# Finer-grained start-up of the first projection: loads, high/low weight splits and x transposes reordered, with one subtraction moved to the GpSimd engine

A Trainium2 kernel in raw Bass, reviewed for correctness before it was run.

## The reference

~~~python
import math
import jax, jax.numpy as jnp
from jax import lax
import numpy as np
D_MODEL = 1024
BATCH = 1
SEQ = 256
DEPTH = 2
CHUNK = 64
Q_BLOCK = 128
HEAD_DIM = 64
A_HEADS = 8
A_KV_HEADS = 2
A_WINDOW = 128
A_WINDOW_CHUNKS = A_WINDOW // CHUNK
B_HEADS = 8
FORGET_BIAS_INIT = 2.0
C_HEADS = D_MODEL // (2 * HEAD_DIM)
A_Q = A_HEADS * HEAD_DIM
A_KV = A_KV_HEADS * HEAD_DIM
B_W = B_HEADS * HEAD_DIM
EVEN_IN = A_Q + 2 * A_KV + 3 * B_W + B_HEADS
EVEN_MIX = A_Q + B_W
C_QK = 2 * C_HEADS * HEAD_DIM
C_V = C_HEADS * 2 * HEAD_DIM
ODD_IN = 2 * C_QK + C_V
D_FF = 2816
N_EXPERTS = 8
TOP_K = 2
D_FF_EXPERT = 3584
MOE_BLOCK = 256
N_EVEN = (DEPTH + 1) // 2
N_ODD = DEPTH // 2
ALPHA = (2.0 * DEPTH) ** 0.25
BETA = (8.0 * DEPTH) ** -0.25
LN_EPS = 1e-5
RMS_EPS = 1e-5
NEG_INF = -1e30
kernel_name = "hybrid_swa_fox_diffattn_moe_deepnorm"
def layer_norm(x, g, b):
    xf = x.astype(jnp.float32)
    mu = jnp.mean(xf, axis=-1, keepdims=True)
    var = jnp.mean(jnp.square(xf - mu), axis=-1, keepdims=True)
    return ((xf - mu) * lax.rsqrt(var + LN_EPS) * g + b).astype(x.dtype)
def alibi_slopes(n):
    return jnp.asarray(2.0 ** (-8.0 * np.arange(1, n + 1) / n), dtype=jnp.float32)
def swiglu(x, w_gate, w_up, w_down):
    return jnp.dot(jax.nn.silu(jnp.dot(x, w_gate)) * jnp.dot(x, w_up), w_down)
def sliding_window_sink_attention(q, k, v, sinks, slopes):
    bsz, seq, n_heads, dh = q.shape
    n_kv = k.shape[2]
    grp = n_heads // n_kv
    n_chunks = seq // CHUNK
    lead = (A_WINDOW_CHUNKS - 1) * CHUNK
    band = A_WINDOW_CHUNKS * CHUNK
    qc = q.reshape(bsz, n_chunks, CHUNK, n_kv, grp, dh)
    pad = ((0, 0), (lead, 0), (0, 0), (0, 0))
    kc = jnp.pad(k, pad).reshape(bsz, n_chunks + A_WINDOW_CHUNKS - 1, CHUNK, n_kv, dh)
    vc = jnp.pad(v, pad).reshape(bsz, n_chunks + A_WINDOW_CHUNKS - 1, CHUNK, n_kv, dh)
    kb = jnp.concatenate([kc[:, j:j + n_chunks] for j in range(A_WINDOW_CHUNKS)], axis=2)
    vb = jnp.concatenate([vc[:, j:j + n_chunks] for j in range(A_WINDOW_CHUNKS)], axis=2)
    s = jnp.einsum('bcikgd,bcjkd->bckgij', qc, kb).astype(jnp.float32) * (dh ** -0.5)
    qi = jnp.arange(CHUNK)[:, None]
    kj = jnp.arange(band)[None, :]
    dist = jnp.abs(qi - kj + lead).astype(jnp.float32)
    s = s - slopes.reshape(n_kv, grp, 1, 1) * dist
    key_pos = jnp.arange(n_chunks)[:, None] * CHUNK + jnp.arange(band)[None, :] - lead
    valid = (key_pos >= 0)[None, :, None, None, None, :]
    s = jnp.where(valid, s, NEG_INF)
    sink = sinks.astype(jnp.float32).reshape(1, 1, n_kv, grp, 1, 1)
    m = jnp.maximum(jnp.max(s, axis=-1, keepdims=True), sink)
    p = jnp.exp(s - m)
    probs = p / (jnp.sum(p, axis=-1, keepdims=True) + jnp.exp(sink - m))
    o = jnp.einsum('bckgij,bcjkd->bcikgd', probs.astype(v.dtype), vb)
    return o.reshape(bsz, seq, n_heads * dh)
def forgetting_attention(q, k, v, log_f):
    bsz, seq, n_heads, dh = q.shape
    cum = jnp.cumsum(log_f.astype(jnp.float32), axis=1).transpose(0, 2, 1)
    outs = []
    for blk in range(seq // Q_BLOCK):
        lo, hi = blk * Q_BLOCK, (blk + 1) * Q_BLOCK
        s = jnp.einsum('bihd,bjhd->bhij', q[:, lo:hi], k[:, :hi]).astype(jnp.float32) * (dh ** -0.5)
        s = s + cum[:, :, lo:hi, None] - cum[:, :, None, :hi]
        causal = jnp.arange(lo, hi)[:, None] >= jnp.arange(hi)[None, :]
        s = jnp.where(causal, s, NEG_INF)
        p = jax.nn.softmax(s, axis=-1)
        outs.append(jnp.einsum('bhij,bjhd->bihd', p.astype(v.dtype), v[:, :hi]))
    return jnp.concatenate(outs, axis=1).reshape(bsz, seq, n_heads * dh)
def differential_attention(q, k, v, lam, slopes):
    bsz, seq, _, n_heads, dh = q.shape
    outs = []
    for blk in range(seq // Q_BLOCK):
        lo, hi = blk * Q_BLOCK, (blk + 1) * Q_BLOCK
        s = jnp.einsum('biphd,bjphd->bphij', q[:, lo:hi], k[:, :hi]).astype(jnp.float32) * (dh ** -0.5)
        tpos = jnp.arange(lo, hi)[:, None]
        spos = jnp.arange(hi)[None, :]
        dist = jnp.abs(tpos - spos).astype(jnp.float32)
        s = s - slopes[:, None, None] * dist
        mask = (spos // CHUNK) <= (tpos // CHUNK)
        s = jnp.where(mask, s, NEG_INF)
        p = jax.nn.softmax(s, axis=-1)
        a = p[:, 0] - lam * p[:, 1]
        outs.append(jnp.einsum('bhij,bjhd->bihd', a.astype(v.dtype), v[:, :hi]))
    return jnp.concatenate(outs, axis=1)
def even_mixer(x, w_in, b_forget, sinks, w_out):
    bsz, seq, _ = x.shape
    h = jnp.dot(x, w_in)
    cuts = [A_Q, A_Q + A_KV, A_Q + 2 * A_KV, A_Q + 2 * A_KV + B_W,
            A_Q + 2 * A_KV + 2 * B_W, A_Q + 2 * A_KV + 3 * B_W]
    qa, ka, va, qb, kb, vb, fb = jnp.split(h, cuts, axis=-1)
    qa = qa.reshape(bsz, seq, A_HEADS, HEAD_DIM)
    ka = ka.reshape(bsz, seq, A_KV_HEADS, HEAD_DIM)
    va = va.reshape(bsz, seq, A_KV_HEADS, HEAD_DIM)
    qb = qb.reshape(bsz, seq, B_HEADS, HEAD_DIM)
    kb = kb.reshape(bsz, seq, B_HEADS, HEAD_DIM)
    vb = vb.reshape(bsz, seq, B_HEADS, HEAD_DIM)
    log_f = jax.nn.log_sigmoid((fb + b_forget).astype(jnp.float32))
    oa = sliding_window_sink_attention(qa, ka, va, sinks, alibi_slopes(A_HEADS))
    ob = forgetting_attention(qb, kb, vb, log_f)
    return jnp.dot(jnp.concatenate([oa, ob], axis=-1), w_out)
def odd_mixer(x, w_in, lq1, lk1, lq2, lk2, subln_g, w_out, lambda_init):
    bsz, seq, _ = x.shape
    h = jnp.dot(x, w_in)
    q, k, v = jnp.split(h, [C_QK, 2 * C_QK], axis=-1)
    q = q.reshape(bsz, seq, 2, C_HEADS, HEAD_DIM)
    k = k.reshape(bsz, seq, 2, C_HEADS, HEAD_DIM)
    v = v.reshape(bsz, seq, C_HEADS, 2 * HEAD_DIM)
    lam = (jnp.exp(jnp.sum(lq1.astype(jnp.float32) * lk1.astype(jnp.float32)))
           - jnp.exp(jnp.sum(lq2.astype(jnp.float32) * lk2.astype(jnp.float32))) + lambda_init)
    o = differential_attention(q, k, v, lam, alibi_slopes(C_HEADS)).astype(jnp.float32)
    o = o * lax.rsqrt(jnp.mean(jnp.square(o), axis=-1, keepdims=True) + RMS_EPS)
    o = (o * subln_g * (1.0 - lambda_init)).astype(x.dtype)
    return jnp.dot(o.reshape(bsz, seq, C_HEADS * 2 * HEAD_DIM), w_out)
def moe_swiglu(x, w_router, w_gate, w_up, w_down):
    bsz, seq, d = x.shape
    xt = x.reshape(-1, d)
    n_tok = xt.shape[0]
    n_assign = n_tok * TOP_K
    logits = jnp.dot(xt, w_router).astype(jnp.float32)
    top_logit, top_e = lax.top_k(logits, TOP_K)
    gate = jax.nn.softmax(top_logit, axis=-1)
    flat_e = top_e.reshape(-1).astype(jnp.int32)
    flat_tok = jnp.arange(n_assign, dtype=jnp.int32) // TOP_K
    order = jnp.argsort(flat_e)
    sorted_e = flat_e[order]
    sorted_tok = flat_tok[order]
    sorted_gate = gate.reshape(-1)[order]
    counts = jnp.bincount(flat_e, length=N_EXPERTS).astype(jnp.int32)
    padded_counts = ((counts + MOE_BLOCK - 1) // MOE_BLOCK) * MOE_BLOCK
    padded_end = jnp.cumsum(padded_counts)
    padded_start = padded_end - padded_counts
    start = jnp.cumsum(counts) - counts
    rank = jnp.arange(n_assign, dtype=jnp.int32) - start[sorted_e]
    dest = padded_start[sorted_e] + rank
    n_rows = n_assign + N_EXPERTS * MOE_BLOCK
    n_blocks = n_rows // MOE_BLOCK
    row_tok = jnp.zeros((n_rows,), jnp.int32).at[dest].set(sorted_tok)
    row_w = jnp.zeros((n_rows,), jnp.float32).at[dest].set(sorted_gate)
    block_e = jnp.minimum(
        jnp.searchsorted(padded_end, jnp.arange(n_blocks, dtype=jnp.int32) * MOE_BLOCK, side='right'),
        N_EXPERTS - 1).astype(jnp.int32)
    x_rows = xt[row_tok].reshape(n_blocks, MOE_BLOCK, d)
    def expert_block(args):
        xb, e = args
        return swiglu(xb, w_gate[e], w_up[e], w_down[e])
    y_rows = lax.map(expert_block, (x_rows, block_e)).reshape(n_rows, d)
    y_rows = y_rows * row_w[:, None].astype(y_rows.dtype)
    out = jax.ops.segment_sum(y_rows, row_tok, num_segments=n_tok)
    return out.reshape(bsz, seq, d)
def setup_inputs(seed: int = 0) -> dict:
    key = jax.random.key(seed)
    ks = iter(jax.random.split(key, 32))
    def nrm(shape, scale):
        return scale * jax.random.normal(next(ks), shape, jnp.float32)
    D = D_MODEL
    return {
        "x": nrm((BATCH, SEQ, D), 1.0),
        "e_w_in": nrm((N_EVEN, D, EVEN_IN), D ** -0.5),
        "e_b_forget": FORGET_BIAS_INIT + nrm((N_EVEN, B_HEADS), 0.1),
        "e_sinks": nrm((N_EVEN, A_HEADS), 0.5),
        "e_w_out": nrm((N_EVEN, EVEN_MIX, D), BETA * EVEN_MIX ** -0.5),
        "e_ln1_g": 1.0 + nrm((N_EVEN, D), 0.02),
        "e_ln1_b": nrm((N_EVEN, D), 0.02),
        "e_w_gate": nrm((N_EVEN, D, D_FF), D ** -0.5),
        "e_w_up": nrm((N_EVEN, D, D_FF), D ** -0.5),
        "e_w_down": nrm((N_EVEN, D_FF, D), BETA * D_FF ** -0.5),
        "e_ln2_g": 1.0 + nrm((N_EVEN, D), 0.02),
        "e_ln2_b": nrm((N_EVEN, D), 0.02),
        "o_w_in": nrm((N_ODD, D, ODD_IN), D ** -0.5),
        "o_lambda_q1": nrm((N_ODD, HEAD_DIM), 0.1),
        "o_lambda_k1": nrm((N_ODD, HEAD_DIM), 0.1),
        "o_lambda_q2": nrm((N_ODD, HEAD_DIM), 0.1),
        "o_lambda_k2": nrm((N_ODD, HEAD_DIM), 0.1),
        "o_subln_g": 1.0 + nrm((N_ODD, 2 * HEAD_DIM), 0.02),
        "o_w_out": nrm((N_ODD, C_V, D), BETA * C_V ** -0.5),
        "o_ln1_g": 1.0 + nrm((N_ODD, D), 0.02),
        "o_ln1_b": nrm((N_ODD, D), 0.02),
        "o_w_router": nrm((N_ODD, D, N_EXPERTS), D ** -0.5),
        "o_w_gate": nrm((N_ODD, N_EXPERTS, D, D_FF_EXPERT), D ** -0.5),
        "o_w_up": nrm((N_ODD, N_EXPERTS, D, D_FF_EXPERT), D ** -0.5),
        "o_w_down": nrm((N_ODD, N_EXPERTS, D_FF_EXPERT, D), BETA * D_FF_EXPERT ** -0.5),
        "o_ln2_g": 1.0 + nrm((N_ODD, D), 0.02),
        "o_ln2_b": nrm((N_ODD, D), 0.02),
    }
def reference(x, e_w_in, e_b_forget, e_sinks, e_w_out, e_ln1_g, e_ln1_b,
              e_w_gate, e_w_up, e_w_down, e_ln2_g, e_ln2_b,
              o_w_in, o_lambda_q1, o_lambda_k1, o_lambda_q2, o_lambda_k2, o_subln_g,
              o_w_out, o_ln1_g, o_ln1_b, o_w_router, o_w_gate, o_w_up, o_w_down,
              o_ln2_g, o_ln2_b):
    for layer in range(DEPTH):
        if layer % 2 == 0:
            i = layer // 2
            mix = even_mixer(x, e_w_in[i], e_b_forget[i], e_sinks[i], e_w_out[i])
            x = layer_norm(ALPHA * x + mix, e_ln1_g[i], e_ln1_b[i])
            ffn = swiglu(x, e_w_gate[i], e_w_up[i], e_w_down[i])
            x = layer_norm(ALPHA * x + ffn, e_ln2_g[i], e_ln2_b[i])
        else:
            i = layer // 2
            lambda_init = 0.8 - 0.6 * math.exp(-0.3 * layer)
            mix = odd_mixer(x, o_w_in[i], o_lambda_q1[i], o_lambda_k1[i], o_lambda_q2[i],
                            o_lambda_k2[i], o_subln_g[i], o_w_out[i], lambda_init)
            x = layer_norm(ALPHA * x + mix, o_ln1_g[i], o_ln1_b[i])
            ffn = moe_swiglu(x, o_w_router[i], o_w_gate[i], o_w_up[i], o_w_down[i])
            x = layer_norm(ALPHA * x + ffn, o_ln2_g[i], o_ln2_b[i])
    return x
_drawn_inputs = setup_inputs
def setup_inputs(seed=0):
    import zlib
    import numpy as np
    out = dict(_drawn_inputs(seed))
    spreads = {}
    factors = {'e_b_forget': 64.0,
     'e_sinks': 8.0,
     'o_lambda_q1': 3.264,
     'o_lambda_k1': 5.007,
     'o_lambda_q2': 3.233,
     'o_lambda_k2': 4.407,
     'o_subln_g': 7.521,
     'o_ln2_g': 7.793,
     'o_ln2_b': 7.844}
    for name, (base, spread) in spreads.items():
        noise = np.random.default_rng([zlib.crc32(name.encode()), seed]).standard_normal(out[name].shape)
        drawn = base * np.exp(spread * noise) if base else spread * noise
        out[name] = __import__('jax').numpy.asarray(drawn.astype(out[name].dtype))
    for name, factor in factors.items():
        out[name] = (out[name] * factor).astype(out[name].dtype)
    return out
~~~

## The kernel before

This version passed the check below.

Parts that the change does not touch are left out, as marked.

~~~python
from contextlib import ExitStack
import numpy as np
import concourse.bass as bass
from concourse import mybir
ALU = mybir.AluOpType
ACT = mybir.ActivationFunctionType
AX_X = mybir.AxisListType.X
F32 = mybir.dt.float32
F32R = mybir.dt.float32r
I32 = mybir.dt.int32
P = 128
D = 1024
TOK = 256
TB = TOK // P
KT = D // P
CHUNK = 64
DH = 64
HEADS = 8
A_Q, A_KV, B_W = 512, 128, 512
D_FF = 2816
N_EXP = 8
D_FFE = 3584
ALPHA = 4.0 ** 0.25
EPS = 1e-5
LAMBDA_INIT = 0.8 - 0.6 * float(np.exp(-0.3))
BIG = 3.0e38
UNIT = 2048
FC = D_FF // 256
EC = D_FFE // 512
U_IN_E, U_OUT, U_FFN, U_IN_O = 10, 4, 3 * FC, 12
K_OUT_E = U_IN_E
K_FFN = K_OUT_E + U_OUT
K_IN_O = K_FFN + U_FFN
K_OUT_O = K_IN_O + U_IN_O
N_DENSE = K_OUT_O + U_OUT
PER_EXP = 6 * EC
SPLIT_AHEAD = 3
N_MOE = N_EXP * PER_EXP
N_PASS1 = N_MOE + SPLIT_AHEAD
DENSE_SLOTS = 7
SLOTS = 14
assert N_DENSE % DENSE_SLOTS == 0 and PER_EXP % SLOTS == 0
assert N_DENSE % SPLIT_AHEAD == 0 and PER_EXP % SPLIT_AHEAD == 0
FFN_ORDER = []
for _c in range(FC):
    FFN_ORDER += [("gate", _c), ("up", _c)] + ([("down", _c - 1)] if _c else [])
FFN_ORDER.append(("down", FC - 1))
EXP_ORDER = []
for _c in range(EC):
    EXP_ORDER += [("gate", _c, 0), ("gate", _c, 1), ("up", _c, 0), ("up", _c, 1)]
    if _c:
        EXP_ORDER += [("down", _c - 1, 0), ("down", _c - 1, 1)]
EXP_ORDER += [("down", EC - 1, 0), ("down", EC - 1, 1)]
C_ID, C_TRI, C_QS, C_IOTA, C_REV, C_TOK, C_ROW, C_END = 0, 128, 384, 388, 516, 524, 526, 534
BIAS_W = 384
B_A, B_B, B_C, B_END = 0, 384, 768, 1152
GROUPS = [("A", 0, 0), ("A", 1, 0), ("B", 0, 0), ("B", 1, 0),
          ("C", 0, 0), ("C", 1, 0), ("C", 0, 1), ("C", 1, 1)]
TR_BEFORE = [0]
for _kind, _qblk, _map in GROUPS:
    TR_BEFORE.append(TR_BEFORE[-1] + (2 * (_qblk + 1) if _kind != "C" or _map == 1 else 0))
WARM_START, WARM_FIRST, WARM_NORM = 9, 4, 12
WARM_ROUTE = 2
WARM_TURN = 4
def hidden_after(what, c):
    if what == "up" and c in (0, FC - 1):
        return c
    if what == "down" and c + 1 < FC - 1:
        return c + 1
    return None
def slope(h):
    return 2.0 ** (-(h + 1))
def dense_slot(k):
    if k < N_DENSE:
        return k % DENSE_SLOTS, k // DENSE_SLOTS + 1
    return moe_slot(k - N_DENSE)
def moe_slot(m):
    s = (m + DENSE_SLOTS) % SLOTS
    return s, (N_DENSE // DENSE_SLOTS if s < DENSE_SLOTS else 0) + m // SLOTS + 1
LAST_SLOT = moe_slot(N_MOE - SLOTS)[0]
TAIL_BANKS = (7, 4, 0, 2)
PICK_AT = (26, 29, 32, 35)
ROWS_AT = (0, 2, 4, 6, 8, 10, 12)
def trunk(nc, x_in, w_dense, w_moe, cst, bias_cst, vec_rows, sinks, b_forget, lam_rows, subln, w_router, out):
    with ExitStack() as ctx:
        def sb(name, shape, dt=F32):
            return ctx.enter_context(nc.sbuf_tensor(name, shape, dt))
        def sem(name):
            return ctx.enter_context(nc.semaphore(name))
# ... lines 90 to 121 left out
        cum_rows = nc.dram_tensor("cum_rows", (8, TOK), F32, kind="Internal").ap()
        pick_row = mx[:, 0, 0:2 * TB].bitcast(I32)
        pick_gate = rec[:, 0, 0:2 * TB]
        y_rows = nc.dram_tensor("y_rows", (N_EXP * P, D), F32, kind="Internal").ap()
        x_slots = nc.dram_tensor("x_slots", (N_EXP * P, D), F32, kind="Internal").ap()
        x_to = sb("x_to", [P, 2 * TB], I32)
        x_rows = nc.dram_tensor("x_rows", (TOK, D), F32, kind="Internal").ap()
# ... lines 129 to 138 left out
        S = [extra[:, 6144 + 2048 * i:8192 + 2048 * i].rearrange("p (h n) -> p h n", h=8) for i in range(2)]
# ... lines 140 to 142 left out
        PT = 2 * PT2 + [None, None, PT2[0], PT2[1]]
        PROB = 2 * S + [S[0], extra[:, 12288:14336].rearrange("p (h n) -> p h n", h=8), S[1], S[1]]
# ... lines 145 to 165 left out
        def expert_hidden(c, f):
            if c < EC - 1:
                return hth[:, f * P:(f + 1) * P], htl[:, f * P:(f + 1) * P]
            return xth[:, f, P:TOK], xtl[:, f, P:TOK]
        def expert_hidden_all(c):
            if c < EC - 1:
                return [t[:, :].rearrange("p (k n) -> p k n", k=4) for t in (hth, htl)]
            return [t[:, 0:4, P:TOK] for t in (xth, xtl)]
        def part_bank(q):
            return ps[(2, 3, 5, 6)[q]]
        def out_bank(nn):
            return ps[5 + nn][:, :].rearrange("p (k n) -> p k n", k=4)
        rt = [spare[:, 16 * i:16 * i + 16].rearrange("p (t n) -> p t n", t=TB) for i in range(16)]
        r1 = [spare[:, 256 + 2 * i:258 + 2 * i] for i in range(9)]
        ident = con[:, C_ID:C_ID + 128]
        tri = con[:, C_TRI:C_TRI + 128]
        ones = con[:, C_TRI + 128:C_TRI + 256]
        iota = con[:, C_IOTA:C_IOTA + 128]
        revidx = con[:, C_REV:C_REV + 8]
        ps = [ctx.enter_context(nc.psum_tensor(f"ps{i}", [P, 512], F32)) for i in range(8)]
        loaded = [sem(f"loaded{i}") for i in range(SLOTS)]
        first_in = sem("first_half_unit_in")
        first_hi = sem("first_half_unit_hi_ready")
        first_lo = sem("first_half_unit_lo_ready")
        c_in = sem("consts_in")
        x_here = [sem(f"x_block{tb}_in") for tb in range(TB)]
        small_in = sem("small_rows_in")
        tables_in = sem("bias_and_router_in")
        gb_in = sem("gain_bias_in")
        hi_rdy = sem("hi_ready")
        lo_rdy = sem("lo_ready")
        w_used = sem("w_used")
        src_rdy = sem("src_ready")
        x_half = sem("x_first_half_ready")
        y_left = sem("branch_sum_left_halves_ready")
        xt_ps = sem("xt_in_psum")
        xth_rdy = sem("xth_ready")
        xtl_rdy = sem("xtl_ready")
        in_ev = sem("proj_evacuated")
# ... lines 205 to 283 left out
        OUT_BANKS = [(0,), (1,), (2,), (3,), None, None, (0, 1), (2, 3)]
# ... lines 285 to 292 left out
        BETWEEN = [{4: [("scores", 0, 4)], 5: [("turn", 0, 0), ("scores", 1, 0)],
# ... lines 294 to 300 left out
        VALUE_ORDER = (0, 1, 2, 3, 6, 7)
        SCORE_ORDER = (0, 2, 1, 3, 4, 6, 5, 7)
        def score_at(h):
            return ps[2 * (h % 2) + h // 4], (h // 2 % 2) * 256
        def unit(t, j):
            return t[:, j % SPLIT_AHEAD, :]
        def as_cols(t, j):
            return unit(t, j).rearrange("p (k n) -> p k n", k=KT)
        def as_rows(t, j):
            return unit(t, j).rearrange("p (k n) -> p k n", k=2)
        def as_half(t, j):
            return unit(t, j).rearrange("p (k n) -> p k n", k=4)
        def yb(tb, n):
            return ps[4 + 2 * tb + n]
        block = ctx.enter_context(nc.Block())
        @block.sync
        def _(sp):
            def load(src, s):
                sp.dma_start(raw[:, s * UNIT:(s + 1) * UNIT], src).then_inc(loaded[s], 16)
            for tb in range(TB):
                sp.dma_start(x[:, tb, :], x_in[0, tb * P:(tb + 1) * P, :]).then_inc(x_here[tb], 16)
            sp.dma_start(raw[:, 0:UNIT // 2], w_dense[0][:, 0:UNIT // 2]).then_inc(first_in, 16)
            sp.dma_start(raw[:, UNIT // 2:UNIT], w_dense[0][:, UNIT // 2:UNIT]).then_inc(loaded[0], 16)
            for k in range(1, N_DENSE):
                if k >= DENSE_SLOTS:
                    sp.wait_ge(lo_rdy, k - DENSE_SLOTS + 1)
                load(w_dense[k], dense_slot(k)[0])
            for m in range(SLOTS):
                if m < DENSE_SLOTS - 1:
                    sp.wait_ge(o_ps, 6)
                elif m == DENSE_SLOTS - 1:
                    for tb in range(TB):
                        sp.wait_ge(src_rdy, 7 + tb)
                        sp.dma_start(x_rows[tb * P:(tb + 1) * P, :], x[:, tb, :]).then_inc(xr_out, 16)
                else:
                    sp.wait_ge(lo_rdy, N_DENSE + m - 2 * DENSE_SLOTS + 1)
                load(w_moe[m], moe_slot(m)[0])
            with sp.Fori(0, N_EXP - 1) as e:
                for j in range(PER_EXP):
                    if j == 4:
                        sp.wait_ge(ye_rdy, e * 2 + 1)
                        sp.dma_start(y_rows[bass.ds(e * P, P), :], y).then_inc(y_out, 16)
                    sp.wait_ge(lo_rdy, e * PER_EXP + (N_DENSE + j + 1))
                    load(w_moe[e * PER_EXP + (SLOTS + j)], moe_slot(SLOTS + j)[0])
            for m in range(SLOTS + (N_EXP - 1) * PER_EXP, N_MOE):
                if m == SLOTS + (N_EXP - 1) * PER_EXP + 4:
                    sp.wait_ge(ye_rdy, (N_EXP - 1) * 2 + 1)
                    sp.dma_start(y_rows[(N_EXP - 1) * P:N_EXP * P, :], y).then_inc(y_out, 16)
                sp.wait_ge(lo_rdy, N_DENSE + m - SLOTS + 1)
                load(w_moe[m], moe_slot(m)[0])
            def store(n):
                for tb in range(TB):
                    for c, done, before in ((slice(0, 512), x_half, 6), (slice(512, D), src_rdy, 8)):
                        sp.wait_ge(done, before + 2 * n + tb + 1)
                        sp.dma_start(out[0, tb * P:(tb + 1) * P, c], xo[:, tb, c]).then_inc(stored, 16)
            sp.wait_ge(flag_rdy, 1)
            more = sp.value_load(flag[0:1, 0:1], min_val=0, max_val=1)
            store(0)
            with sp.If(more > 0):
                sp.wait_ge(stored, 64)
                for m in range(SLOTS):
                    load(w_moe[m], moe_slot(m)[0])
                with sp.Fori(N_EXP, 2 * N_EXP - 1) as e:
                    for j in range(PER_EXP):
                        sp.wait_ge(lo_rdy, e * PER_EXP + (N_DENSE + j + 1))
                        load(w_moe[(e - N_EXP) * PER_EXP + (SLOTS + j)], moe_slot(SLOTS + j)[0])
                for m in range(SLOTS + (N_EXP - 1) * PER_EXP, N_PASS1):
                    sp.wait_ge(lo_rdy, N_DENSE + N_MOE + m - SLOTS + 1)
                    load(w_moe[m], moe_slot(m)[0])
                store(1)
                sp.wait_ge(stored, 128)
            with sp.Else():
                sp.wait_ge(stored, 64)
        @block.gpsimd
        def _(pool):
            pool.wait_ge(loaded[0], 16)
            pool.dma_start(snk[:, 0, :], sinks.partition_broadcast(P)).then_inc(small_in, 16)
            pool.dma_start(snk[:, 2, :], b_forget.partition_broadcast(P)).then_inc(small_in, 16)
            pool.dma_start(lam_in, lam_rows[0:3].partition_broadcast(P)).then_inc(small_in, 16)
            pool.dma_start(lam_in2, lam_rows[3].partition_broadcast(P)).then_inc(small_in, 16)
            pool.dma_start(sub_g, subln.partition_broadcast(P)).then_inc(small_in, 16)
            pool.wait_ge(loaded[1], 16)
            pool.dma_start(bias, bias_cst).then_inc(tables_in, 16)
            pool.dma_start(wr[:, :, :], w_router).then_inc(tables_in, 16)
            pool.memset(hth[:, :].bitcast(F32), 0.0).then_inc(zeros_rdy, 1)
            pool.wait_ge(zeros_rdy, 1)
            pool.wait_ge(cum_rdy, 1)
            pool.dma_start(cum_rows, cum_t).then_inc(cum_out, 16)
            pool.wait_ge(cum_out, 16)
            pool.dma_start(cum_all, cum_rows.partition_broadcast(P)).then_inc(cum_in, 16)
            for e in range(N_EXP):
                for c in (slice(0, 512), slice(512, D)):
                    pool.dma_start(x_slots[e * P:(e + 1) * P, c], hth[:, :].bitcast(F32)).then_inc(slots_zero, 16)
            for n, (s, v) in enumerate(((o_ev, 4), (src_rdy, 2), (o_ps, 6))):
                pool.wait_ge(s, v)
                pool.dma_start(gb_extra, vec_rows[n].partition_broadcast(P)).then_inc(gb_in, 16)
            def gather_rows(n):
                pool.wait_ge(ix_rdy, n - (N_EXP - 1))
                pool.wait_ge(ga_ps, n)
                pool.indirect_dma_start(out=xg, out_offset=None, in_=x_rows[:, :],
                                        in_offset=bass.IndirectOffsetOnAxis(ap=slot_tok[:, 0:1], axis=0),
                                        bounds_check=TOK - 1, oob_is_err=False).then_inc(ga_in, 16)
            pool.wait_ge(s_max, 8 * len(GROUPS))
            pool.memset(y, 0.0).then_inc(ye_rdy, 1)
# ... lines 405 to 419 left out
            for i in range(2 * TB):
                pool.indirect_dma_start(out=picked[i], out_offset=None, in_=y_rows[:, :],
                                        in_offset=bass.IndirectOffsetOnAxis(ap=pick_row[:, i:i + 1], axis=0),
                                        bounds_check=N_EXP * P - 1, oob_is_err=False).then_inc(pick_in, 16)
            pool.wait_ge(lo_rdy, N_DENSE + N_MOE - SLOTS + 1)
            pool.dma_start(gb_last, vec_rows[3].partition_broadcast(P)).then_inc(gb_in, 16)
            pool.wait_ge(flag_rdy, 1)
            more = pool.value_load(flag[0:1, 0:1], min_val=0, max_val=1)
            with pool.If(more > 0):
                pool.wait_ge(xr_out, 32)
                for n in range(N_EXP, 2 * N_EXP + 1):
                    gather_rows(n)
                pool.wait_ge(lo_rdy, N_DENSE + N_MOE + N_PASS1)
                pool.dma_start(gb_last, vec_rows[3].partition_broadcast(P)).then_inc(gb_in, 16)
            with pool.Else():
                pool.nop()
        @block.tensor
        def _(pe):
# ... lines 438 to 442 left out
            def keep_warm(n, bank, tile=ident):
                for _ in range(n):
                    mm(ps[bank][:, 0:P], tile, tile, start=True, stop=True)
            def turn(t, tiles=range(4), wait=True):
                src = acc if t in (1, 4) else x
                for j in tiles:
# ... lines 449 to 451 left out
                    if t == 0:
                        pe.wait_ge(x_here[tb], 16)
                        pe.wait_ge(c_in, 16)
                    elif t == 1:
                        pe.wait_ge(o_ev, 2 * half + tb + 1)
# ... lines 457 to 463 left out
                    r.then_inc(xt_ps, 1)
                if wait:
                    turned(t, tiles[-1])
            def turned(t, i):
                pe.wait_ge(xth_rdy, 4 * t + i + 1)
                pe.wait_ge(xtl_rdy, 4 * t + i + 1)
            def to_rows(k, bank, t=None):
                h, l = as_cols(whi, k), as_cols(wlo, k)
                for b in range(2):
                    for kt in range(KT):
                        if t and (b, kt) == (0, 4):
                            turned(t, 3)
                        c = slice(b * P, b * P + P)
                        r = three(ps[bank][:, b * TOK:(b + 1) * TOK], h[:, kt, c], l[:, kt, c],
                                  xth[:, kt, :], xtl[:, kt, :], kt == 0, kt == KT - 1)
                return r
            def to_rows_wide(k, bank, t=None):
                h, l = as_cols(whi, k), as_cols(wlo, k)
                for b in range(2):
                    for kt in range(KT):
                        if t and (b, kt) == (0, 4):
                            turned(t, 3)
                        c = slice(b * P, b * P + P)
                        mm(ps[bank + b][:, :], h[:, kt, c], xt[:, kt, :, :], start=kt == 0, stop=False)
                        r = mm(ps[bank + b][:, 0:TOK], l[:, kt, c], xth[:, kt, :], start=False, stop=kt == KT - 1)
                return r
            def to_cols(k, bank, n, blocks=range(TB)):
                h, l = as_cols(whi, k), as_cols(wlo, k)
                for tb in blocks:
                    for kt in range(KT):
                        if (k, tb, kt) == (0, 0, KT // 2):
                            pe.wait_ge(lo_rdy, 1)
                        if (k, tb, kt) == (0, 1, 0):
                            turned(0, 3)
                        t = slice(tb * P, tb * P + P)
                        r = three(ps[bank][:, tb * 256:tb * 256 + n], xth[:, kt, t], xtl[:, kt, t],
                                  h[:, kt, 0:n], l[:, kt, 0:n], kt == 0, kt == KT - 1)
                return r
            def project(k0, kinds):
                g = 0 if k0 == 0 else 4
                seen = 0 if k0 == 0 else U_IN_E
                for i, width in enumerate(kinds):
                    k = k0 + i
                    if i >= 2:
                        pe.wait_ge(in_ev, seen + i - 1)
                    if k == 0:
                        pe.wait_ge(first_lo, 1)
                    else:
                        pe.wait_ge(lo_rdy, k + 1)
                    r = to_cols(k, 4 + i % 2, width) if width else to_rows(k, 4 + i % 2, 3 if k == K_IN_O else None)
                    r.then_inc(w_used, 1)
                    if k == 3:
                        cumulate()
                    for what, j, n in BETWEEN[g // 4].get(i, ()):
                        if n:
                            pe.wait_ge(in_ev, seen + n)
                        if what == "scores":
                            scores(j)
                        if what == "turn":
                            turn_probs(j)
                        if what == "values":
                            values(j)
            def scores(g):
                kind, qblk, mp = GROUPS[g]
                nk = P * (qblk + 1)
                q_cols = slice(qblk * P, qblk * P + P)
                if g in (2, 4):
                    pe.wait_ge(o_ev, g)
# ... lines 532 to 546 left out
            def cumulate():
# ... lines 548 to 553 left out
                mm(o[:, P:TOK], logf[:, 0, :], ones, start=True, stop=False)
                mm(o[:, P:TOK], logf[:, 1, :], tri, start=False, stop=True).then_inc(cum_ps, 1)
            def turn_probs(g):
                n = TR_BEFORE[g]
# ... lines 558 to 609 left out
            def out_rows(k0, u, tb, parts=range(4)):
                pe.wait_ge(lo_rdy, k0 + u + 1)
                mix(k0 + u, tb, u == 0, u == U_OUT - 1,
                    lambda r2, tb: xth[:, 2 * u + r2, tb * P:(tb + 1) * P],
# ... lines 614 to 634 left out
            def odd_end():
# ... lines 636 to 640 left out
                out_rows(k0, 1, 0)
                turn(4, (2, 3), False)
                turned(4, 1)
                out_rows(k0, 2, 0)
                turned(4, 3)
                for u in range(2):
                    out_rows(k0, u, 1)
                out_rows(k0, 2, 1, range(2))
                out_rows(k0, 3, 0)
                out_rows(k0, 2, 1, range(2, 4))
                out_rows(k0, 3, 1)
            def down(c, tb, k):
                h, l = hidden(c)
                mix(k, tb, c == 0, c == FC - 1,
                    lambda r2, tb: h[:, r2, tb * P:(tb + 1) * P],
                    lambda r2, tb: l[:, r2, tb * P:(tb + 1) * P])
            pe.wait_ge(zeroed, 1)
            keep_warm(WARM_START, 5, htmp[:, 0:P])
            turn(0, wait=False)
            keep_warm(WARM_FIRST, 5)
            turned(0, 1)
            project(0, [256] + 7 * [None] + [256, 256])
            even_end()
            turn(2, wait=False)
            keep_warm(WARM_TURN, 6)
            turned(2, 2)
            for i, (what, c) in enumerate(FFN_ORDER):
                k = K_FFN + i
                pe.wait_ge(lo_rdy, k + 1)
                if what == "down":
                    if c < FC - 2:
                        pe.wait_ge(f_lo, c + 1)
                        down(c, 0, k)
                        down(c, 1, k)
                    elif c == FC - 1:
                        pe.wait_ge(f_lo, c)
# ... lines 677 to 681 left out
                else:
# ... lines 683 to 685 left out
                    r.then_inc(w_used, 1)
            turn(3, wait=False)
            keep_warm(WARM_TURN, 6)
            turned(3, 2)
# ... lines 690 to 794 left out
            def expert(e, last=False, again=False):
# ... lines 796 to 807 left out
                for j, (what, c, half) in enumerate(EXP_ORDER):
                    if j == 0:
                        pe.wait_ge(ga_left, e + 1)
                    if j == 1:
                        pe.wait_ge(ga_hi, e + 1)
                        pe.wait_ge(ga_lo, e + 1)
                    pe.wait_ge(lo_rdy, e * PER_EXP + (N_DENSE + j + 1))
                    if what == "down":
                        if half == 0:
# ... lines 817 to 883 left out
        def _(act):
            A = act.activation
            def hi(wait, used, j, slot):
                act.wait_ge(loaded[slot], wait)
                if used is not None:
                    act.wait_ge(w_used, used)
                A(unit(whi, j), raw[:, slot * UNIT:(slot + 1) * UNIT], ACT.Copy).then_inc(hi_rdy, 1)
            def split(k):
                s, n = dense_slot(k)
                hi(16 * n, k - SPLIT_AHEAD + 1 if k >= SPLIT_AHEAD else None, k, s)
            def splits(k):
                if k + 2 not in (K_FFN, K_IN_O, N_DENSE):
                    split(k + SPLIT_AHEAD)
            def turned(t, tiles=range(4)):
                for i in tiles:
                    tb, half, bank = tile_of(t, i)
                    act.wait_ge(xt_ps, 4 * t + i + 1)
                    A(xt_plain[tb][:, 4 * half:4 * half + 4, :] if t == 5 else
                      xth[:, 4 * half:4 * half + 4, tb * P:(tb + 1) * P],
                      ps[bank][:, :].rearrange("p (k n) -> p k n", k=4), ACT.Copy).then_inc(xth_rdy, 1)
            chained = [0]
            def link(r):
# ... lines 906 to 935 left out
            def probs_out(g):
# ... lines 937 to 941 left out
                for half in range(2):
                    for kt in range(GROUPS[g][1] + 1):
# ... lines 944 to 946 left out
                        A(PT[g][:, kt, half * 512:(half + 1) * 512], ps[prob_banks(g)[n % 2]][:, :],
                          ACT.Copy).then_inc(pt_ev, 1)
                        n += 1
            def between(layer, i):
# ... lines 951 to 963 left out
            def evac_even(i):
# ... lines 965 to 977 left out
                elif i < 8:
                    r = A(kb[:, 2 * (i - 6):2 * (i - 6) + 2, :], b, ACT.Copy)
                else:
                    r = A(ve[:, :, A_KV + (i - 8) * 256:A_KV + (i - 7) * 256], b, ACT.Copy)
                r.then_inc(in_ev, 1)
            def evac_odd(i):
                b = ps[4 + i % 2][:, :].rearrange("p (b t) -> p b t", b=2)
                act.wait_ge(w_used, K_IN_O + i + 1)
                if i >= 8:
                    r = A(vo[:, :, (i - 8) * 256:(i - 7) * 256], b, ACT.Copy)
                else:
                    blk = 4 * (i // 4) + 2 * (i % 2)
                    if i % 4 < 2:
                        for s in range(2):
                            r = A(qo[:, blk + s, :], b[:, s, :], ACT.Copy,
                                  scale=con[:, C_QS + (blk + s) % 4:C_QS + (blk + s) % 4 + 1])
                    else:
                        r = A(ko[:, blk:blk + 2, :], b, ACT.Copy)
                r.then_inc(in_ev, 1)
            act.dma_start(con[:, :], cst).then_inc(c_in, 16)
            act.wait_ge(c_in, 16)
            A(lam[:, 0:1], con[:, 0:1], ACT.Copy)
            turned(0, (0, 1))
            act.wait_ge(first_in, 16)
            A(whi[:, 0, 0:UNIT // 2], raw[:, 0:UNIT // 2], ACT.Copy).then_inc(first_hi, 1)
            turned(0, (2, 3))
            act.wait_ge(loaded[0], 16)
            A(whi[:, 0, UNIT // 2:UNIT], raw[:, UNIT // 2:UNIT], ACT.Copy).then_inc(hi_rdy, 1)
            split(1)
            split(2)
            for k in range(N_DENSE):
                if k < U_IN_E:
                    evac_even(k)
                if K_IN_O <= k < K_OUT_O:
                    evac_odd(k - K_IN_O)
                if k == K_FFN - 1:
                    norm(k, 0, 2)
                if K_FFN <= k < K_IN_O:
                    what, c = FFN_ORDER[k - K_FFN]
                    if what == "gate":
                        act.wait_ge(w_used, k + 1)
                        if c:
                            act.wait_ge(f_lo, c)
                        for b in range(2):
                            A(gate_sum[:, b, :], ps[b][:, TOK:], ACT.Copy).then_inc(f_part, 1)
                        act.wait_ge(f_gate, c + 1)
                        A(htmp[:, :], htmp[:, :], ACT.Silu).then_inc(f_silu, 1)
                    if what == "up":
# ... lines 1026 to 1028 left out
                        for b in range(2):
                            A(up_sum[:, b, :], ps[2 + b][:, TOK:], ACT.Copy).then_inc(f_part, 1)
                    n = hidden_after(what, c)
                    if n is not None:
                        act.wait_ge(w_used, k + 1)
                        act.wait_ge(f_h, n + 1)
                        if n == 0:
                            act.wait_ge(slots_zero, 2 * N_EXP * 16)
                        A(hidden(n)[0], gate_sum, ACT.Copy).then_inc(f_hi, 1)
                if k == K_IN_O - 1:
                    norm(k, 1, 3)
                if k == N_DENSE - 1:
                    norm(k, 2, 5)
                if k == 3:
                    act.wait_ge(cum_ps, 2)
                    A(cum_t, ps[7][0:8, 0:TOK], ACT.Copy).then_inc(cum_rdy, 1)
                if k not in (U_IN_E - 1, N_DENSE - 1):
                    splits(k)
# ... lines 1047 to 1082 left out
            def hidden_hi(e, c):
                act.wait_ge(m_tr, e * EC + (c + 1))
                A(expert_hidden_all(c)[0], ps[4][:, :].rearrange("p (k n) -> p k n", k=4), ACT.Copy).then_inc(m_hi, 1)
            def expert(e, last=False, again=False):
                for j, (what, c, half) in enumerate(EXP_ORDER):
# ... lines 1088 to 1092 left out
                    if j == PER_EXP - 1:
                        if last:
                            act.wait_ge(y_half, 1)
                            A(out_half(xth, 0), out_bank(0), ACT.Copy).then_inc(ye_rdy, 1)
                        act.wait_ge(w_used, e * PER_EXP + (N_DENSE + j + 1))
                        if not (last or again):
                            act.wait_ge(y_out, e * 16 + 16)
                        for nn in range(1 if last else 0, 2):
                            A(out_half(xth, nn) if last or again else y[:, nn * 512:(nn + 1) * 512].rearrange(
                                "p (k n) -> p k n", k=4), out_bank(nn), ACT.Copy).then_inc(ye_rdy, 1)
                    if j == 6 and last:
                        A(acc[:, :, :], x[:, :, :], ACT.Copy, scale=ALPHA).then_inc(acc_rdy, 1)
                    if j < PER_EXP - 3 or not last:
                        hi(e * (16 * (PER_EXP // SLOTS)) + 16 * n, e * PER_EXP + (N_DENSE + j + 1), j, s)
                    if j == 6 and (last or again):
                        act.wait_ge(oht_ps, e - (N_EXP - 2))
                        A(ohot_t[:, :], ps[7][:, 0:256], ACT.Copy).then_inc(oht_rdy, 1)
                    if (what, half) == ("up", 1) and c < EC - 1:
                        gated(e, j, c)
# ... lines 1112 to 1147 left out
        def _(dve):
# ... lines 1149 to 1153 left out
            def lo(count, j, slot):
                dve.wait_ge(hi_rdy, count)
                dve.tensor_tensor(unit(wlo, j), raw[:, slot * UNIT:(slot + 1) * UNIT],
                                  unit(whi, j).bitcast(F32), ALU.subtract).then_inc(lo_rdy, 1)
            def split(k):
                lo(k + 1, k, dense_slot(k)[0])
            def splits(k):
                if k + 2 not in (K_FFN, K_IN_O, N_DENSE):
                    split(k + SPLIT_AHEAD)
            def turned(t, tiles=range(4)):
                for i in tiles:
                    tb, half, bank = tile_of(t, i)
                    part = (slice(None), slice(4 * half, 4 * half + 4), slice(tb * P, (tb + 1) * P))
                    dve.wait_ge(xth_rdy, 4 * t + i + 1)
                    dve.tensor_tensor(xtl[part], ps[bank][:, :].rearrange("p (k n) -> p k n", k=4),
                                      xth[part].bitcast(F32), ALU.subtract).then_inc(xtl_rdy, 1)
            def score_max(g):
                kind, qblk, _ = GROUPS[g]
# ... lines 1172 to 1283 left out
            def norm_end(n, tb, roots, gb):
# ... lines 1285 to 1289 left out
                dve.wait_ge(std_rdy, roots + tb + 1)
                link(dve.reciprocal(std[:, tb, 0:1], std[:, tb, 0:1]))
                for c, done in ((slice(0, 512), x_half), (slice(512, D), src_rdy)):
                    dve.scalar_tensor_tensor(out=x[:, tb, c], in0=x[:, tb, c], scalar=std[:, tb, 0:1],
                                             in1=gb[:, 1, c], op0=ALU.mult, op1=ALU.add).then_inc(done, 1)
            def norm(k, n, roots, t):
                norm_sum(k, n, 0)
                norm_end(n, 0, roots, gb_extra)
                norm_sum(k, n, 1)
                norm_end(n, 1, roots, gb_extra)
                if k < N_DENSE - 1:
                    turned(t)
                    split(k - 1 + SPLIT_AHEAD)
            dve.memset(htmp[:, 0:P], 0.0).then_inc(zeroed, 1)
            link(dve.memset(eps[:, :], EPS))
            dve.wait_ge(c_in, 16)
            turned(0, (0, 1))
            for part, ready, done in ((slice(0, UNIT // 2), first_hi, first_lo), (slice(UNIT // 2, UNIT), hi_rdy, lo_rdy)):
                dve.wait_ge(ready, 1)
                dve.tensor_tensor(wlo[:, 0, part], raw[:, part], whi[:, 0, part].bitcast(F32), ALU.subtract).then_inc(done, 1)
                if ready is first_hi:
                    turned(0, (2, 3))
            split(1)
            split(2)
            for k in range(N_DENSE):
                if k < U_IN_E:
                    between(0, k)
                if K_IN_O <= k < K_OUT_O:
                    between(1, k - K_IN_O)
                if k == K_FFN - 1:
                    norm(k, 0, 0, 2)
                if K_FFN <= k < K_IN_O:
                    what, c = FFN_ORDER[k - K_FFN]
                    if what != "down":
                        n0, o, done = (0, gate_sum, f_gate) if what == "gate" else (2, up_sum, f_up)
                        for b in range(2):
                            dve.wait_ge(f_part, 4 * c + n0 + b + 1)
                            r = dve.tensor_tensor(o[:, b, :], ps[n0 + b][:, 0:TOK], o[:, b, :], ALU.add)
                        r.then_inc(done, 1)
                    if what == "up":
                        dve.wait_ge(f_up, c + 1)
# ... lines 1331 to 1333 left out
                    if n is not None:
                        h, l = hidden(n)
                        dve.wait_ge(f_hi, n + 1)
                        dve.tensor_tensor(l, gate_sum, h.bitcast(F32), ALU.subtract).then_inc(f_lo, 1)
                if k == K_IN_O - 1:
                    norm(k, 1, 2, 3)
# ... lines 1340 to 1354 left out
                if k == 1:
# ... lines 1356 to 1382 left out
                    dve.tensor_tensor(logf[:, :, :], fz[:, 8, :].rearrange("p (t n) -> p t n", t=TB),
                                      fz[:, 7, :].rearrange("p (t n) -> p t n", t=TB), ALU.subtract).then_inc(fg_v, 1)
                if k == 3:
                    dve.wait_ge(tables_in, 2 * 16)
# ... lines 1387 to 1397 left out
            rev_b = revidx.unsqueeze(1).to_broadcast([P, TB, 8])
            def second_unit_lo(part):
                j, s = N_DENSE + 1, dense_slot(N_DENSE + 1)[0]
                dve.wait_ge(hi_rdy, j + 1)
                c = slice(part * (UNIT // 2), (part + 1) * (UNIT // 2))
                return dve.tensor_tensor(unit(wlo, j)[:, c], raw[:, s * UNIT:(s + 1) * UNIT][:, c],
# ... lines 1404 to 1411 left out
            for tb in range(TB):
# ... lines 1413 to 1421 left out
                if tb == 0:
# ... lines 1423 to 1426 left out
                    dve.tensor_scalar(ohot[:, 0, :], iota, 1.0, pos[:, 0, 0:1], ALU.add, ALU.is_equal).then_inc(oh0_rdy, 1)
            dve.tensor_tensor(r1[2], r1[1], r1[0], ALU.subtract).then_inc(top_v, 1)
            dve.memset(gates[:, :, 0:1], 0.0)
            dve.memset(posm[:, :, 16:17], -1.0)
# ... lines 1431 to 1482 left out
            def hidden_lo(e, c):
                dve.wait_ge(m_hi, e * EC + (c + 1))
                h, l = expert_hidden_all(c)
                dve.tensor_tensor(l, ps[4][:, :].rearrange("p (k n) -> p k n", k=4), h.bitcast(F32),
                                  ALU.subtract).then_inc(m_lo, 1)
            def picked_sum(i):
                if i == 0:
# ... lines 1490 to 1525 left out
            for q in range(4):
# ... lines 1527 to 1533 left out
                if q % 2:
                    r.then_inc(ga_left if q == 1 else ga_lo, 1)
            second_unit_lo(1).then_inc(lo_rdy, 1)
            split(N_DENSE - 1 + SPLIT_AHEAD)
            dve.tensor_scalar(posm[:, :, 0:8], pos, -1.0, None, ALU.add)
# ... lines 1539 to 1574 left out
            def last_norm(n):
# ... lines 1576 to 1584 left out
                for tb in range(TB):
                    dve.wait_ge(std_rdy, 2 * n + 2 + tb + 1)
                    link(dve.reciprocal(std[:, tb, 0:1], std[:, tb, 0:1]))
                    for c, done in ((slice(0, 512), x_half), (slice(512, D), src_rdy)):
                        dve.scalar_tensor_tensor(out=xo[:, tb, c], in0=xo[:, tb, c], scalar=std[:, tb, 0:1],
                                                 in1=gb_last[:, 1, c], op0=ALU.mult, op1=ALU.add).then_inc(done, 1)
            with dve.Fori(0, N_EXP - 1) as e:
                expert(e)
# ... lines 1593 to 1666 left out
def kernel(**inputs):
# ... lines 1668 to 1688 left out
    args = [nc.dram_tensor(k, v.shape, mybir.dt.from_np(v.dtype), kind="ExternalInput").ap()
            for k, v in arrays.items()]
    out = nc.dram_tensor("out", (1, TOK, D), F32, kind="ExternalOutput").ap()
# ... lines 1692 to 1695 left out
~~~

## The change

The change shortens the time before the first real matmul. The first weight unit is split in quarters and the second in halves. The second x block and most of the constants table are loaded later, and the transposes of that x block move inside the first projection. GpSimd computes the low part of the first quarter while the Vector engine handles the first transposed tile. The tensor engine waits for each piece just before the K-tiles that need it.

~~~diff
--- before.py
+++ after.py
@@ -58,9 +58,9 @@
           ("C", 0, 0), ("C", 1, 0), ("C", 0, 1), ("C", 1, 1)]
 TR_BEFORE = [0]
 for _kind, _qblk, _map in GROUPS:
     TR_BEFORE.append(TR_BEFORE[-1] + (2 * (_qblk + 1) if _kind != "C" or _map == 1 else 0))
-WARM_START, WARM_FIRST, WARM_NORM = 9, 4, 12
+WARM_START, WARM_FIRST, WARM_NORM = 9, 6, 12
 WARM_ROUTE = 2
 WARM_TURN = 4
 def hidden_after(what, c):
     if what == "up" and c in (0, FC - 1):
@@ -184,10 +184,16 @@
         revidx = con[:, C_REV:C_REV + 8]
         ps = [ctx.enter_context(nc.psum_tensor(f"ps{i}", [P, 512], F32)) for i in range(8)]
         loaded = [sem(f"loaded{i}") for i in range(SLOTS)]
         first_in = sem("first_half_unit_in")
-        first_hi = sem("first_half_unit_hi_ready")
-        first_lo = sem("first_half_unit_lo_ready")
+        q0_hi = sem("first_quarter_unit_hi_ready")
+        q0_lo = sem("first_quarter_unit_lo_ready")
+        q1_hi = sem("second_quarter_unit_hi_ready")
+        q1_lo = sem("second_quarter_unit_lo_ready")
+        q2_lo = sem("third_quarter_unit_lo_ready")
+        second_in = sem("second_unit_first_half_in")
+        second_hi = sem("second_unit_first_half_hi_ready")
+        table_in = sem("other_consts_in")
         c_in = sem("consts_in")
         x_here = [sem(f"x_block{tb}_in") for tb in range(TB)]
         small_in = sem("small_rows_in")
         tables_in = sem("bias_and_router_in")
@@ -316,13 +322,18 @@
         @block.sync
         def _(sp):
             def load(src, s):
                 sp.dma_start(raw[:, s * UNIT:(s + 1) * UNIT], src).then_inc(loaded[s], 16)
-            for tb in range(TB):
-                sp.dma_start(x[:, tb, :], x_in[0, tb * P:(tb + 1) * P, :]).then_inc(x_here[tb], 16)
+            sp.dma_start(x[:, 0, :], x_in[0, 0:P, :]).then_inc(x_here[0], 16)
             sp.dma_start(raw[:, 0:UNIT // 2], w_dense[0][:, 0:UNIT // 2]).then_inc(first_in, 16)
             sp.dma_start(raw[:, UNIT // 2:UNIT], w_dense[0][:, UNIT // 2:UNIT]).then_inc(loaded[0], 16)
-            for k in range(1, N_DENSE):
+            sp.dma_start(x[:, 1, :], x_in[0, P:TOK, :]).then_inc(x_here[1], 16)
+            sp.dma_start(raw[:, UNIT:UNIT + UNIT // 2], w_dense[1][:, 0:UNIT // 2]).then_inc(second_in, 16)
+            sp.dma_start(raw[:, UNIT + UNIT // 2:2 * UNIT], w_dense[1][:, UNIT // 2:UNIT]).then_inc(loaded[1], 16)
+            sp.dma_start(con[:, P:], cst[:, P:]).then_inc(table_in, 16)
+            for k in range(2, N_DENSE):
+                if k == DENSE_SLOTS:
+                    sp.wait_ge(q0_lo, 1)
                 if k >= DENSE_SLOTS:
                     sp.wait_ge(lo_rdy, k - DENSE_SLOTS + 1)
                 load(w_dense[k], dense_slot(k)[0])
             for m in range(SLOTS):
@@ -372,8 +383,11 @@
             with sp.Else():
                 sp.wait_ge(stored, 64)
         @block.gpsimd
         def _(pool):
+            pool.wait_ge(q0_hi, 1)
+            pool.tensor_tensor(wlo[:, 0, 0:UNIT // 4], raw[:, 0:UNIT // 4], whi[:, 0, 0:UNIT // 4].bitcast(F32),
+                               ALU.subtract).then_inc(q0_lo, 1)
             pool.wait_ge(loaded[0], 16)
             pool.dma_start(snk[:, 0, :], sinks.partition_broadcast(P)).then_inc(small_in, 16)
             pool.dma_start(snk[:, 2, :], b_forget.partition_broadcast(P)).then_inc(small_in, 16)
             pool.dma_start(lam_in, lam_rows[0:3].partition_broadcast(P)).then_inc(small_in, 16)
@@ -486,16 +500,28 @@
                         c = slice(b * P, b * P + P)
                         mm(ps[bank + b][:, :], h[:, kt, c], xt[:, kt, :, :], start=kt == 0, stop=False)
                         r = mm(ps[bank + b][:, 0:TOK], l[:, kt, c], xth[:, kt, :], start=False, stop=kt == KT - 1)
                 return r
+            def first_waits(kt):
+                if kt == 0:
+                    turned(0, 0)
+                    pe.wait_ge(q0_lo, 1)
+                if kt == 2:
+                    pe.wait_ge(q1_lo, 1)
+                if kt == 4:
+                    turn(0, (2, 3), False)
+                    turned(0, 1)
+                    pe.wait_ge(q2_lo, 1)
+                if kt == 6:
+                    pe.wait_ge(lo_rdy, 1)
             def to_cols(k, bank, n, blocks=range(TB)):
                 h, l = as_cols(whi, k), as_cols(wlo, k)
                 for tb in blocks:
                     for kt in range(KT):
-                        if (k, tb, kt) == (0, 0, KT // 2):
-                            pe.wait_ge(lo_rdy, 1)
-                        if (k, tb, kt) == (0, 1, 0):
-                            turned(0, 3)
+                        if k == 0 and tb == 0:
+                            first_waits(kt)
+                        if (k, tb) == (0, 1) and kt in (0, 4):
+                            turned(0, 2 + kt // 4)
                         t = slice(tb * P, tb * P + P)
                         r = three(ps[bank][:, tb * 256:tb * 256 + n], xth[:, kt, t], xtl[:, kt, t],
                                   h[:, kt, 0:n], l[:, kt, 0:n], kt == 0, kt == KT - 1)
                 return r
@@ -505,11 +531,9 @@
                 for i, width in enumerate(kinds):
                     k = k0 + i
                     if i >= 2:
                         pe.wait_ge(in_ev, seen + i - 1)
-                    if k == 0:
-                        pe.wait_ge(first_lo, 1)
-                    else:
+                    if k:
                         pe.wait_ge(lo_rdy, k + 1)
                     r = to_cols(k, 4 + i % 2, width) if width else to_rows(k, 4 + i % 2, 3 if k == K_IN_O else None)
                     r.then_inc(w_used, 1)
                     if k == 3:
@@ -655,11 +679,10 @@
                     lambda r2, tb: h[:, r2, tb * P:(tb + 1) * P],
                     lambda r2, tb: l[:, r2, tb * P:(tb + 1) * P])
             pe.wait_ge(zeroed, 1)
             keep_warm(WARM_START, 5, htmp[:, 0:P])
-            turn(0, wait=False)
+            turn(0, (0, 1), False)
             keep_warm(WARM_FIRST, 5)
-            turned(0, 1)
             project(0, [256] + 7 * [None] + [256, 256])
             even_end()
             turn(2, wait=False)
             keep_warm(WARM_TURN, 6)
@@ -993,19 +1016,25 @@
                                   scale=con[:, C_QS + (blk + s) % 4:C_QS + (blk + s) % 4 + 1])
                     else:
                         r = A(ko[:, blk:blk + 2, :], b, ACT.Copy)
                 r.then_inc(in_ev, 1)
-            act.dma_start(con[:, :], cst).then_inc(c_in, 16)
+            act.dma_start(con[:, 0:P], cst[:, 0:P]).then_inc(c_in, 16)
             act.wait_ge(c_in, 16)
             A(lam[:, 0:1], con[:, 0:1], ACT.Copy)
-            turned(0, (0, 1))
             act.wait_ge(first_in, 16)
-            A(whi[:, 0, 0:UNIT // 2], raw[:, 0:UNIT // 2], ACT.Copy).then_inc(first_hi, 1)
-            turned(0, (2, 3))
+            A(whi[:, 0, 0:UNIT // 4], raw[:, 0:UNIT // 4], ACT.Copy).then_inc(q0_hi, 1)
+            turned(0, (0,))
+            A(whi[:, 0, UNIT // 4:UNIT // 2], raw[:, UNIT // 4:UNIT // 2], ACT.Copy).then_inc(q1_hi, 1)
+            turned(0, (1,))
             act.wait_ge(loaded[0], 16)
             A(whi[:, 0, UNIT // 2:UNIT], raw[:, UNIT // 2:UNIT], ACT.Copy).then_inc(hi_rdy, 1)
-            split(1)
+            turned(0, (2, 3))
+            act.wait_ge(second_in, 16)
+            A(whi[:, 1, 0:UNIT // 2], raw[:, UNIT:UNIT + UNIT // 2], ACT.Copy).then_inc(second_hi, 1)
+            act.wait_ge(loaded[1], 16)
+            A(whi[:, 1, UNIT // 2:UNIT], raw[:, UNIT + UNIT // 2:2 * UNIT], ACT.Copy).then_inc(hi_rdy, 1)
             split(2)
+            act.wait_ge(table_in, 16)
             for k in range(N_DENSE):
                 if k < U_IN_E:
                     evac_even(k)
                 if K_IN_O <= k < K_OUT_O:
@@ -1301,17 +1330,25 @@
                     turned(t)
                     split(k - 1 + SPLIT_AHEAD)
             dve.memset(htmp[:, 0:P], 0.0).then_inc(zeroed, 1)
             link(dve.memset(eps[:, :], EPS))
-            dve.wait_ge(c_in, 16)
-            turned(0, (0, 1))
-            for part, ready, done in ((slice(0, UNIT // 2), first_hi, first_lo), (slice(UNIT // 2, UNIT), hi_rdy, lo_rdy)):
-                dve.wait_ge(ready, 1)
-                dve.tensor_tensor(wlo[:, 0, part], raw[:, part], whi[:, 0, part].bitcast(F32), ALU.subtract).then_inc(done, 1)
-                if ready is first_hi:
-                    turned(0, (2, 3))
-            split(1)
+            def first_lo(j, a, b):
+                return dve.tensor_tensor(wlo[:, j, a:b], raw[:, j * UNIT + a:j * UNIT + b],
+                                         whi[:, j, a:b].bitcast(F32), ALU.subtract)
+            turned(0, (0,))
+            dve.wait_ge(q1_hi, 1)
+            first_lo(0, UNIT // 4, UNIT // 2).then_inc(q1_lo, 1)
+            turned(0, (1,))
+            dve.wait_ge(hi_rdy, 1)
+            first_lo(0, UNIT // 2, 3 * UNIT // 4).then_inc(q2_lo, 1)
+            first_lo(0, 3 * UNIT // 4, UNIT).then_inc(lo_rdy, 1)
+            turned(0, (2, 3))
+            dve.wait_ge(second_hi, 1)
+            first_lo(1, 0, UNIT // 2)
+            dve.wait_ge(hi_rdy, 2)
+            first_lo(1, UNIT // 2, UNIT).then_inc(lo_rdy, 1)
             split(2)
+            dve.wait_ge(table_in, 16)
             for k in range(N_DENSE):
                 if k < U_IN_E:
                     between(0, k)
                 if K_IN_O <= k < K_OUT_O:
~~~

## The check

The check is the build for the chip, then a run in the instruction-level simulator with its race detector on. The run must end, and the outputs must be finite and agree with the reference within bounds. The ways it can end:

A. it passes
B. a data race: two accesses to the same memory (SBUF, PSUM or DRAM) that nothing orders, a PSUM bank conflict among them
C. a semaphore race: a wait that different increments can meet, or an increment or clear that is not ordered with a wait and can change what the wait sees
D. deadlock or hang: instructions wait on each other for ever, whether the build finds the cycle, the simulator stops, or the run times out
E. NaN or inf turns up in an output or on the way
F. wrong values: finite, but they differ from the reference by more than the check allows
G. a read of memory that was never written or still holds another tile's data, or an access out of bounds
H. the build refuses the kernel: no space, an operand or instruction that the hardware rules do not allow, or a check of the builder such as low-precision accumulation
I. the chip stops the program with an error

## The review, before the run

**Weight unit 0.** `as_cols` makes each K-tile 256 columns, so a quarter of 512 columns is two K-tiles.
- `first_waits` asks for `q0_lo` at kt 0, `q1_lo` at 2, `q2_lo` at 4 and `lo_rdy` ≥ 1 at 6. These match the ranges 0:512, 512:1024, 1024:1536 and 1536:2048.
- Each low part follows its high part: Pool waits `q0_hi`, DVE waits `q1_hi`, then `hi_rdy` ≥ 1. ACT raises these only after `first_in` or `loaded[0]`, so the raw data is ordered by transitivity.

**Reuse of unit 0.**
- Pool is a new reader of raw slot 0, and `lo_rdy` does not cover it. SP adds `sp.wait_ge(q0_lo, 1)` at k = 7, before it reloads that slot.
- ACT rewrites `whi[:, 0]` for unit 3 after `w_used` ≥ 1. PE reaches that increment only past `q0_lo`, so Pool's read and write are finished.
- DVE's next write of `wlo[:, 0]` follows `hi_rdy` ≥ 4, hence the same chain.

**Weight unit 1.** The halves signal `second_in` and `loaded[1]`. DVE waits `second_hi`, then `hi_rdy` ≥ 2. The first low half has no increment, but the second half's `lo_rdy` follows it on the in-order Vector queue. The FFN sums already use this pattern.

**Counts.**
- `loaded[0]` and `loaded[1]` still get 16 each, so `16 * n` stays right for units 7 and 8.
- `hi_rdy` and `lo_rdy` each reach 3 after `split(2)`, as before.
- Every partial load has its own semaphore. This matters because the Trainium skill's page "DMA: Bandwidth & Descriptors" says one queue does not complete in order.

**x transposes.** Tiles are still turned in the order 0, 1, 2, 3 on PE, ACT and DVE, so `4 * t + i + 1` holds. PE waits for tile 0 at (tb 0, kt 0), 1 at (0, 4), 2 at (1, 0) and 3 at (1, 4). Unit 1 uses both blocks and starts after tile 3.

**Banks.** `tile_of` is not shown.
- The old code turned all four tiles and wrote bank 5 at once, so the tiles are not in bank 5.
- It wrote bank 4 before tiles 2 and 3 were drained, so those two are not there, and transposing them inside the open bank 4 group does not clear its bits.
- Tile 1 in bank 4 would now be a conflict. The old order does not exclude it.

**Deadlock.**
- ACT blocks on tiles 2 and 3 only after raising `hi_rdy` to 1.
- PE reaches `turn(0, (2, 3), False)` after `q0_lo` and `q1_lo`, which need only `first_in`, x block 0 and the identity.
- `x_here[1]` comes from an SP load with no wait before it.
- DVE signals `lo_rdy` before it asks for tiles 2 and 3. No cycle was found.

**Constants.**
- The identity is columns 0:128, exactly what `c_in` now covers, so the transposes and `keep_warm` are safe.
- ACT and DVE wait `table_in` before their k loops, ahead of `C_QS` and the index tables.
- PE has no such wait, but `cumulate` reads `ones` and `tri` after unit 3's `lo_rdy` ≥ 4. DVE raises that inside its loop, after `table_in`.
- The two DMAs into `con` write disjoint columns.

**Operands on Pool.** The new `pool.tensor_tensor` takes [128, 512] SBUF operands, all starting at partition 0, and touches no PSUM. The "GPSIMD Engine Reference" page of the Trainium skill describes elementwise `tensor_tensor` there as fp32 compute, and subtracting the rounded part is numerically benign. It may contend with DVE for the shared port, which costs time only. The next Pool compute, the `hth` memset, reads nothing from it.

**Left-over names.** The old semaphores `first_hi` and `first_lo` are gone, and their visible uses are replaced. The DVE-local function `first_lo` shadows nothing.

**Least trust.** The Pool subtraction deserves it: its output appears to share the float32r-style type of `whi`, and no visible earlier Pool compute writes that type. The hidden bank of tile 1 comes second.

A 89%, B 3%, C 1%, D 2%, E 0.5%, F 1%, G 0.5%, H 2.5%, I 0.5%.

Forecast: A

## The result

The version passed the check. It also gave the right result on a Trainium2 chip.

## An earlier try

An earlier version of this change failed with a data race:

~~~text
RaceCondition: Single-core race (core 0)
WRITE(raw) without proper synchronization with prior op READ(raw) which is Pool instruction #6, but this WRITE is only synchronized with Pool instructions through #4. The current op is SDMA packets on HWDGE queue of SP (qSPDynamicHW) engines 0,1,2,3,4,5,6,7,8,9,10,11,12,13,14,15 (#12 on engine 0).
Prior Instruction I-1251 :  PL TensorTensor wait:S[first_quarter_unit_hi_ready]>=1 out=[dt.float32r@wlo_set:[[6144, 128], [1, 512]]] in=[dt.float32@raw_set:[[28672, 128], [1, 512]], dt.float32@whi_set:[[6144, 128], [1, 512]]] op=AluOpType.subtract  update:S[first_quarter_unit_lo_ready]++1
Current Instruction I-65 :  SP DMACopy wait:S[lo_ready]>=1 out=[dt.float32@raw_set:[[28672, 128], [1, 2048]]] in=[dt.float32@w_dense_set+1835008:[[2048, 128], [1, 2048]]] queue=qSPDynamicHW mode=Copy oob_is_err=True cce_op=AluOpType.bypass single_packet=False ant_dge_precooked=True  update:S[loaded0]+=16
~~~

From that version to this one:

~~~diff
--- before.py
+++ after.py
@@ -325,18 +325,20 @@
                 sp.dma_start(raw[:, s * UNIT:(s + 1) * UNIT], src).then_inc(loaded[s], 16)
             sp.dma_start(x[:, 0, :], x_in[0, 0:P, :]).then_inc(x_here[0], 16)
             sp.dma_start(raw[:, 0:UNIT // 2], w_dense[0][:, 0:UNIT // 2]).then_inc(first_in, 16)
             sp.dma_start(raw[:, UNIT // 2:UNIT], w_dense[0][:, UNIT // 2:UNIT]).then_inc(loaded[0], 16)
             sp.dma_start(x[:, 1, :], x_in[0, P:TOK, :]).then_inc(x_here[1], 16)
             sp.dma_start(raw[:, UNIT:UNIT + UNIT // 2], w_dense[1][:, 0:UNIT // 2]).then_inc(second_in, 16)
             sp.dma_start(raw[:, UNIT + UNIT // 2:2 * UNIT], w_dense[1][:, UNIT // 2:UNIT]).then_inc(loaded[1], 16)
             sp.dma_start(con[:, P:], cst[:, P:]).then_inc(table_in, 16)
             for k in range(2, N_DENSE):
+                if k == DENSE_SLOTS:
+                    sp.wait_ge(q0_lo, 1)
                 if k >= DENSE_SLOTS:
                     sp.wait_ge(lo_rdy, k - DENSE_SLOTS + 1)
                 load(w_dense[k], dense_slot(k)[0])
             for m in range(SLOTS):
                 if m < DENSE_SLOTS - 1:
                     sp.wait_ge(o_ps, 6)
                 elif m == DENSE_SLOTS - 1:
                     for tb in range(TB):
                         sp.wait_ge(src_rdy, 7 + tb)
~~~

## Why

The riskiest change moves one reader of raw slot 0 to another engine. Before, every low half was computed on the Vector engine, so its `lo_rdy` count showed that the raw unit had been read. Now Pool computes the low part of columns 0:512 of unit 0 and signals `q0_lo`, which `lo_rdy` does not include.

The earlier try shows what that costs. SP refills slot 0 with unit 7, since `DENSE_SLOTS` is 7. The trace confirms it: the source offset 1835008 is 7 × 128 × 2048. That load waited only `S[lo_ready]>=1`. The Vector engine reaches its first `lo_rdy` through `q1_hi`, two transposed tiles and `hi_rdy`, none of which depends on Pool's subtraction. The detector reported that the write "is only synchronized with Pool instructions through #4", while the read was "Pool instruction #6".

The printed diff between the two versions is only this:

`if k == DENSE_SLOTS:` / `sp.wait_ge(q0_lo, 1)`

This version passed, so that wait decides it. SP issues in order, so later refills of the slot are covered as well.

The reuse of the split buffers needed no such extra wait. ACT rewrites `whi[:, 0]` for unit 3 with `used` = 3 − `SPLIT_AHEAD` + 1 = 1. PE gives the first `w_used` only after `first_waits(0)` has met `pe.wait_ge(q0_lo, 1)`, so Pool is finished by then. The Vector engine overwrites `wlo[:, 0]` after `hi_rdy` ≥ 4, which comes from that same ACT copy. The reported race is on `raw`, the one of these three buffers refilled without a path through PE's `w_used`.

The pieces of unit 0 match the K-tiles. `as_cols` gives 256 columns per K-tile. The waits at kt 0, 2, 4 and 6 therefore guard columns 0, 512, 1024 and 1536 onward. Moving one of them two K-tiles later would let PE read an unwritten quarter (not run).

Unit 1 is loaded as two DMAs with separate semaphores, `second_in` and `loaded[1]`. Its first low half carries no increment, but the second half's `lo_rdy` follows it on the in-order Vector engine. `hi_rdy` and `lo_rdy` still stand at 3 after `split(2)`, so every later threshold holds. An extra increment on either semaphore would shift them all (not run).

The constants beyond the identity arrive under `table_in`. ACT and DVE wait for it before their k loops. PE reads `ones` and `tri` in `cumulate` after `lo_rdy` ≥ 4, which DVE raises inside its loop, past that wait.

There is no cycle at `turn(0, (2, 3), False)`. PE gets there after `q0_lo`, `q1_lo` and tile 0. Those need the loads that SP issues without waiting, the identity, Pool's subtraction, and copies and subtractions that ACT and DVE make before they ask for tiles 2 and 3.

The `float32r` output of Pool's subtraction was accepted by the build, and the values agreed. The body of `tile_of` is left out, so it is only the pass that shows the banks of the four tiles do not conflict. Whether the new order saves time is not shown.

## On a chip

A simulator pass does not by itself show that real engine timing keeps to the modelled order; here the version also gave the right result on a Trainium2 chip. The speed gain stays open, because the Trainium skill's page "SBUF — State Buffer" says a Vector instruction with two SBUF inputs contends with a GpSimd instruction that reads SBUF, and Pool's quarter can overlap the Vector engine's quarters. No timing was shown.

## The review in hindsight

The forecast was right. The deciding step was "Pool is a new reader of raw slot 0, and `lo_rdy` does not cover it. SP adds `sp.wait_ge(q0_lo, 1)` at k = 7". That is exactly the line the failed earlier try lacked, with the same buffer, engine and unit.

The review also separated the raw slot, which needed a new wait, from `whi` and `wlo`, which are covered through `w_used`. That separation agrees with the single race reported.

Its two places of least trust, Pool writing a float32r-style output and the hidden bank of tile 1, were open from the lines shown. The pass closed both. The trace also confirms the output type, `dt.float32r@wlo_set`.

## What to carry to other kernels

When part of a stage moves to another engine, list every buffer that part reads as well as those it writes. For each one, find the next writer, and for those it writes also the next readers, and check that each one's wait reaches the new engine's completion. A counter kept by the old engine no longer stands for the whole stage, unless that engine waits for the new one first. Buffers recycled through a common consumer may be covered already, while an input slot refilled by a DMA that waits only on the old counter needs its own wait.
